# A change to a kernel

A Trainium2 kernel in raw Bass. Each change is traced through the code before it is run; then its result is given, and at the end why.

## The inputs

From the reference program:

~~~python
D_MODEL = 1024
BATCH = 1
SEQ = 1024
DEPTH = 2
DEC_BATCH = 8
DEC_SEQ = 4
PAST_LEN = 1024
PAGE_SIZE = 128
N_MIXERS = 2
N_SWA_LAYERS = (DEPTH + 1) // 2
N_MLA_LAYERS = DEPTH // 2
SWA_HEADS = 16
SWA_KV_HEADS = 4
SWA_GROUP = SWA_HEADS // SWA_KV_HEADS
SWA_HEAD_DIM = 64
WINDOW = 128
SWA_BLOCK = WINDOW
MLA_HEADS = 16
MLA_Q_LORA = 384
MLA_KV_LORA = 256
MLA_NOPE = 64
MLA_ROPE = 32
MLA_V = 64
MLA_Q_BLOCK = 128
ROPE_THETA = 10000.0
N_GROUPS = 8
EXPERTS_PER_GROUP = 8
N_EXPERTS = N_GROUPS * EXPERTS_PER_GROUP
TOP_K = 2
D_EXPERT = 256
MOE_BLOCK = 128
RMS_EPS = 1e-6
NEG_INF = -1e30
kernel_name = 'hybrid_swa_mla_hmoe_step'
~~~

The reference program's inputs, by name, type and shape:

~~~text
x_prompt: float32 [1, 1024, 1024]
x_sample: float32 [8, 4, 1024]
cache_swa_k: float32 [1, 8, 128, 4, 64]
cache_swa_v: float32 [1, 8, 128, 4, 64]
cache_mla_latent: float32 [1, 80, 128, 256]
cache_mla_krope: float32 [1, 80, 128, 32]
page_table: int32 [8, 8]
norm_attn: float32 [2, 1024]
norm_ffn: float32 [2, 1024]
norm_final: float32 [1024]
swa_w_qkv: float32 [1, 1024, 1536]
swa_b_qkv: float32 [1, 1536]
swa_sinks: float32 [1, 16]
swa_w_o: float32 [1, 1024, 1024]
swa_b_o: float32 [1, 1024]
mla_w_dqkv: float32 [1, 1024, 672]
mla_norm_q: float32 [1, 384]
mla_norm_kv: float32 [1, 256]
mla_w_uq: float32 [1, 384, 1536]
mla_w_uk: float32 [1, 256, 16, 64]
mla_w_uv: float32 [1, 256, 16, 64]
mla_w_o: float32 [1, 1024, 1024]
moe_w_group: float32 [2, 1024, 8]
moe_b_group: float32 [2, 8]
moe_w_expert: float32 [2, 1024, 64]
moe_b_expert: float32 [2, 64]
moe_w_gate: float32 [2, 64, 1024, 256]
moe_w_up: float32 [2, 64, 1024, 256]
moe_w_down: float32 [2, 64, 256, 1024]
~~~

## The kernel

This version passes the check below. Parts that the changes do not touch are left out, as marked.

~~~python
from contextlib import ExitStack
import numpy as np
import concourse.bass as bass
from concourse import mybir
F32 = mybir.dt.float32
I32 = mybir.dt.int32
ACT = mybir.ActivationFunctionType
ALU = mybir.AluOpType
AX = mybir.AxisListType
P = 128
D = 1024
SEQ = 1024
NB = 8
NT = 4
NS = NB * NT
PT = SEQ // P
TILES = PT + 1
ROWS = TILES * P
KC = D // P
# ... lines 20 to 23 left out
WIN = 128
QKV = (HEADS + 2 * KVH) * HD
KVW = KVH * HD
QL = 384
KVL = 256
NOPE = 64
ROPE = 32
QD = NOPE + ROPE
DQ = QL + KVL + ROPE
PAGE = 128
PAGES = 8
NG = 8
EPG = 8
NE = NG * EPG
DE = 256
# ... lines 39 to 43 left out
RING = 3
EPS = 1e-6
NEG = -1e30
SLOPES = [2.0 ** (-8.0 * h / HEADS) for h in range(1, HEADS + 1)]
PAD_ROW = 4096
def shape_constants():
# ... lines 50 to 55 left out
    first = np.where(ok & (k >= WIN), -dist, NEG)
    sb = np.zeros((P, WIN + NT))
# ... lines 58 to 103 left out
def wait_if(eng, sem, n):
    if not isinstance(n, int) or n > 0:
        eng.wait_ge(sem, n)
def wait_apart(eng, sem, n, passed):
    eng.wait_ge(sem, n)
    eng.sem_inc(passed, 1)
class Chain:
    def __init__(self, eng, sem, per_tile=0):
        self.eng, self.sem, self.per_tile, self.base, self.n = eng, sem, per_tile, 0, 0
    def tile(self, t):
        self.base, self.n = t * self.per_tile, 0
    def link(self, ins):
        self.n += 1
        ins.then_inc(self.sem, 1)
        self.eng.wait_ge(self.sem, self.base + self.n)
# ... lines 119 to 122 left out
class Phase:
    def __init__(self, nc, stack, tag):
        self.nc, self.stack, self.tag, self.taken = nc, stack, tag, []
        stack.callback(self.release)
# ... lines 127 to 133 stand in the diff
        return self.stack.enter_context(self.nc.psum_tensor(self.tag + name, shape, dt))
    def sem(self, name):
        self.taken.append(self.nc.alloc_semaphore(self.tag + name))
        return self.taken[-1]
    def sems(self, name, n):
        return [self.sem(f"{name}{i}") for i in range(n)]
def setup_phase(nc, io, dram, cst):
    with ExitStack() as stack:
        c = Phase(nc, stack, "s_")
        zeros = c.sb("zeros", [P, 2 * D])
        loaded, zeroed, stored = c.sem("loaded"), c.sem("zeroed"), c.sem("stored")
        block = stack.enter_context(nc.Block())
# ... lines 146 to 152 left out
        def _(eng):
# ... lines 154 to 157 left out
            eng.dma_start(dram["x0"][NS:P, :], zeros[0:pad, 0:D]).then_inc(stored, 16)
            eng.dma_start(dram["x0"][0:NS, :], io["x_sample"].rearrange("b t d -> (b t) d")).then_inc(stored, 16)
            eng.wait_ge(stored, 48)
        @block.vector
        def _(eng):
            eng.memset(zeros[:], 0.0).then_inc(zeroed, 1)
            eng.memset(cst["ones"][:], 1.0).then_inc(zeroed, 1)
def swa_attention_phase(nc, io, dram, cst, space, outer):
# ... lines 166 to 169 left out
    with ExitStack() as stack:
        c = Phase(nc, stack, "a_")
        gain = c.sb("gain", [P, D])
# ... lines 173 to 182 left out
        cache_in = c.sem("cache_in")
# ... lines 184 to 188 left out
        with ExitStack() as inner:
# ... lines 190 to 206 left out
            w_in, small_in = c.sems("w_in", 3), c.sem("small_in")
            x_in = c.sems("x_in", 2)
            sq_done, ms_done, rms_done, h_done = (c.sem(n) for n in ("sq_done", "ms_done", "rms_done", "h_done"))
            t_made, t_done = c.sem("t_made"), c.sem("t_done")
            qkv_made, q_done, kv_done, klast_done = c.sem("qkv_made"), c.sem("q_done"), c.sem("kv_done"), c.sem("klast_done")
            s_made, s_done, p_done = c.sem("s_made"), c.sem("s_done"), c.sem("p_done")
            pT_made, pT_done, o_made, o_done = (c.sem(n) for n in ("pT_made", "pT_done", "o_made", "o_done"))
            es_in, es_done, rden_done = c.sem("es_in"), c.sem("es_done"), c.sem("rden_done")
            chain, kv_out = c.sem("chain"), c.sem("kv_out")
# ... lines 216 to 226 left out
            def _(eng):
                xp = io["x_prompt"][0].rearrange("(t p) d -> t p d", p=P)
                eng.dma_start(x[:, 0, :], xp[0]).then_inc(x_in[0], 16)
                wv = io["swa_w_qkv"][0].rearrange("(p c) n -> p c n", c=KC)
                for n in (2, 0, 1):
                    for k in range(0, KC, 2):
                        cols = slice(512 * n, 512 * n + 512)
                        eng.dma_start(w[:, k:k + 2, cols], wv[:, k:k + 2, cols]).then_inc(w_in[n], 16)
                    if n == 2:
                        eng.dma_start(x[:, 1, :], xp[1]).then_inc(x_in[1], 16)
                for t in range(2, TILES):
# ... lines 238 to 242 left out
                    eng.wait_ge(h_done, t - 1)
                    eng.dma_start(x[:, t % 2, :], xp[t] if t < PT else dram["x0"][:]).then_inc(x_in[t % 2], 16)
# ... lines 245 to 250 left out
            def _(eng):
                eng.dma_start(gain[:], io["norm_attn"][0:1, :].partition_broadcast(P)).then_inc(small_in, 16)
                eng.dma_start(bias[:], io["swa_b_qkv"].partition_broadcast(P)).then_inc(small_in, 16)
                eng.dma_start(sink[:], io["swa_sinks"].partition_broadcast(P)).then_inc(small_in, 16)
# ... lines 255 to 566 left out
def swa_sample_attention(nc, io, dram, cst, oT_all, w_o, stack, q, klast, v, sink, cached, ps_t, ps_q, ps_s, ps_p, ps_o):
# ... lines 568 to 570 left out
    with ExitStack() as inner:
# ... lines 572 to 586 left out
        flat = ps_o[:].rearrange("p a j -> p (a j)")
        banks = [ps_s[:, n // 2, n % 2, :] for n in range(4)]
        block = inner.enter_context(nc.Block())
# ... lines 590 to 614 left out
        def _(eng):
# ... lines 616 to 640 left out
            for half in range(2):
# ... lines 642 to 644 left out
                eng.tensor_copy(pnT[:, 4 * half:4 * half + 4].rearrange("p b r -> p (b r)"), (flat if half else ps_q[:])[0:NT]).then_inc(pT_done, 1)
# ... lines 646 to 703 left out
def tail_phase(nc, io, dram, cst, layer, space, lg, gates):
    ident = cst["ident"]
    T = TILES
    ORDER = [0, PT] + list(range(1, PT))
    oT_all, xr, w_o, misc = space["oT"], space["xr"], space["w_o"], space["misc"]
    x = xr[:, 0:2 * D].rearrange("p (s d) -> p s d", s=2)
    gain = xr[:, 2 * D:3 * D]
    x1 = misc[:, 0:2 * D].rearrange("p (s d) -> p s d", s=2)
    b_out, junk = misc[:, 2 * D:3 * D], misc[:, 3 * D:4 * D]
    b_o = io["swa_b_o"]
    with ExitStack() as stack:
        c = Phase(nc, stack, f"m{layer}_")
        w = space["ring"]
        wr = c.sb("wr", [P, KC, NG + NE])
        b_r = c.sb("b_r", [P, NG + NE])
        ss = c.sb("ss", [P, 2, 2])
        ms, rms, rstd = (c.sb(n, [P, 2, 1]) for n in ("ms", "rms", "rstd"))
        xg = c.sb("xg", [P, 3, D])
# ... lines 722 to 727 stand in the diff
        rows_i = c.sb("rows_i", [P, NCOL], I32)
        toks_i = c.sb("toks_i", [P, NCOL], I32)
# ... lines 730 to 738 left out
        wide = c.sb("wide", [P, NG, EPG])
# ... lines 740 to 759 left out
        ps_x = c.ps("ps_x", [P, D])
        ps_gu = c.ps("ps_gu", [P, 2, 2, DE])
# ... lines 762 to 768 stand in the diff
             "yo_made", "biased", "x1_done", "sq_done", "ms_done", "rms_done", "ho_done", "hoT_made", "hoT_done", "r_made", "r_done",
             "oh_done", "cum_made", "tbl_in", "tbl_made", "toks_done", "rows_done", "exp_in", "exp_done", "chain"))
        gu_in, down_in = c.sems("gu_in", RING), c.sems("down_in", RING)
        xg_in, y_out = c.sems("xg_in", 3), c.sems("y_out", 2)
        (xT_made, xT_done, gu_made, act_done, h_done, hT_made, hT_done, y_made, y0_done, y1_done, ov_in, ov_made, over_done) = (
            c.sem(n) for n in ("xT_made", "xT_done", "gu_made", "act_done", "h_done", "hT_made", "hT_done",
                               "y_made", "y0_done", "y1_done", "ov_in", "ov_made", "over_done"))
        (v_w_in, v_x_in, v_y_out, v_ix, v_xT_made, v_xT_done, v_gu_made, v_act_done, v_h_done, v_hT_made, v_hT_done, v_y_made,
         v_y_done, v_passed) = (c.sem("v_" + n) for n in (
# ... lines 778 to 791 stand in the diff
            with eng.If(n > 0):
                body(0)
# ... lines 794 to 798 left out
        def _(eng):
            def load_gate_up(k):
                for s in range(2):
                    for n, src in enumerate((wg, wu)):
                        eng.dma_start(w[:, k % RING, s, n, :], src[2 * k + s]).then_inc(gu_in[k % RING], 16)
            def load_down(k):
                for s in range(2):
                    eng.dma_start(w[:, k % RING, s, 2, :], wd[2 * k + s]).then_inc(down_in[k % RING], 16)
            def load_parts(k, parts):
                for s, n in parts:
                    eng.dma_start(w[:, k % RING, s, n, :], (wg, wu, wd)[n][2 * k + s]).then_inc((down_in if n == 2 else gu_in)[k % RING], 16)
            def load_x(i):
                t = ORDER[i]
                if layer:
                    src = rows("x_attn")[t]
                else:
                    src = dram["x0"] if t == PT else prompt[t]
                eng.dma_start(x[:, i % 2, :], src).then_inc(x_in[i % 2], 16)
            def overflow(j):
                for s in range(2):
                    e = eng.value_load(over_i[0:1, bass.ds(j + s * OVPAIRS, 1)], min_val=0, max_val=NE - 1)
                    for n, src in enumerate((wg, wu, wd)):
                        eng.dma_start(w[:, EPAIRS % RING, s, n, :], src[e]).then_inc(v_w_in, 16)
# ... lines 822 to 832 stand in the diff
            eng.wait_ge(ho_done, T)
            eng.wait_ge(x1_out[0], 16 * 5)
            eng.wait_ge(x1_out[1], 16 * 4)
            load_parts(1, ((0, 0), (0, 1), (1, 0), (0, 2)))
            load_parts(2, ((1, 0), (1, 1), (1, 2)))
            for k in range(RING, EPAIRS):
                eng.wait_ge(gu_made, k - RING + 1)
                load_gate_up(k)
                eng.wait_ge(y_made, k - RING + 1)
                load_down(k)
            eng.wait_ge(y_made, EPAIRS - RING + 1)
            each_overflow(eng, overflow)
        @block.gpsimd
        def _(eng):
# ... lines 847 to 852 left out
            def gather_over(tok):
                eng.indirect_dma_start(out=xo[:], out_offset=None, in_=dram["normed"],
                                       in_offset=bass.IndirectOffsetOnAxis(ap=tok, axis=0),
                                       bounds_check=SEQ + NS - 1, oob_is_err=False).then_inc(v_x_in, 16)
            def overflow(j):
# ... lines 858 to 862 left out
                eng.indirect_dma_start(out=dram["expert_rows"], out_offset=bass.IndirectOffsetOnAxis(ap=row, axis=0),
                                       in_=y[:, 0, :], in_offset=None,
# ... lines 865 to 871 stand in the diff
            eng.wait_ge(wiped, 2)
            eng.wait_ge(h_out[0], 16 * 5)
# ... lines 874 to 877 left out
            for k in range(EPAIRS):
# ... lines 879 to 885 left out
                eng.indirect_dma_start(out=dram["expert_rows"], out_offset=bass.IndirectOffsetOnAxis(ap=rows_i[:, k:k + 1], axis=0),
# ... lines 887 to 889 left out
            eng.wait_ge(v_x_in, 16)
            for u in range(2):
# ... lines 892 to 904 stand in the diff
            for i, t in enumerate(ORDER):
                sl = i % 2
# ... lines 907 to 914 left out
                eng.dma_start(rows("x_ffn")[t], x1[:, sl, :]).then_inc(x1_out[sl], 16)
                eng.wait_ge(ms_done, i + 1)
                eng.activation(rms[:, sl, :], ms[:, sl, :], ACT.Sqrt).then_inc(rms_done, 1)
                eng.wait_ge(ho_done, i + 1)
                eng.dma_start(rows("normed")[t], y[:, sl, :]).then_inc(h_out[sl], 16)
# ... lines 920 to 933 left out
            def overflow(j):
                eng.wait_ge(v_xT_made, j + 1)
                eng.copy(xT[:, 0], ps_x[:].rearrange("p (c j) -> p c j", c=KC)).then_inc(v_xT_done, 1)
# ... lines 937 to 942 stand in the diff
                if k:
                    eng.wait_ge(h_done, k)
                eng.activation(act[:], ps_gu[:, k % 2, 0, :], ACT.Silu).then_inc(act_done, 1)
                if k + 1 < EPAIRS:
# ... lines 947 to 952 stand in the diff
                eng.wait_ge(x1_out[1], 16 * 4)
                eng.dma_start(space["x_last"], dram["x_ffn"].rearrange("(t p) d -> p t d", p=P)).then_inc(last_in, 16)
# ... lines 955 to 962 stand in the diff
            link = ch.link
            eng.memset(xg[:], 0.0).then_inc(wiped, 1)
            eng.memset(xo[:], 0.0).then_inc(wiped, 1)
# ... lines 966 to 968 left out
            link(eng.tensor_scalar(pre[:, 0, :], par64[:], 0.5, None, ALU.mult))
# ... lines 970 to 976 stand in the diff
                else:
                    eng.wait_ge(x_in[i % 2], 16 * (i // 2) + 16)
                if i >= 2:
                    eng.wait_ge(x1_out[i % 2], 16 * (i // 2))
# ... lines 981 to 996 left out
            def norm(i):
# ... lines 998 to 1005 left out
                if i >= 2:
# ... lines 1007 to 1012 stand in the diff
                link(eng.tensor_reduce(top, src, AX.X, ALU.max))
# ... lines 1014 to 1017 left out
                else:
# ... lines 1019 to 1024 stand in the diff
                first_of_max(lg[:, t, 0:NG], gmax[:, t:t + 1], ohg[:], cst["valid"][:, t:t + 1] if t == PT else None)
                link(eng.tensor_tensor(wide[:], lg[:, t, NG:].rearrange("p (g e) -> p g e", g=NG),
                                       ohg[:].unsqueeze(2).to_broadcast([P, NG, EPG]), ALU.mult))
# ... lines 1028 to 1031 left out
                link(eng.tensor_tensor(oh[:, t].rearrange("p k (g e) -> p k g e", g=NG),
                                       ohg[:].unsqueeze(1).unsqueeze(3).to_broadcast([P, 2, NG, EPG]),
                                       oh12[:].unsqueeze(2).to_broadcast([P, 2, NG, EPG]), ALU.mult))
# ... lines 1035 to 1170 left out
            def gated(k):
# ... lines 1172 to 1174 left out
                eng.tensor_tensor(h[:, k % 2], act[:], ps_gu[:, k % 2, 1, :], ALU.mult).then_inc(h_done, 1)
# ... lines 1176 to 1205 left out
        def _(eng):
# ... lines 1207 to 1236 left out
            def count(i):
                eng.wait_ge(oh_done, 2 * i + 1)
                wait_if(eng, tbl_in, 4 * i)
                eng.matmul(ps_c[:, 0:NE], cst["before"][:], ohs[:, i, :], start=True, stop=False)
                ins = eng.matmul(ps_c[:, 0:NE], cst["ones"][:], pre[:, i, :], start=False, stop=True)
                if i == T - 1:
                    eng.wait_ge(oh_done, 2 * T)
                    ins = eng.matmul(ps_c[:, NE:2 * NE], cst["ones"][:], pre[:, T, :], start=True, stop=True)
                ins.then_inc(cum_made, 1)
# ... lines 1246 to 1250 left out
            for i, t in enumerate(ORDER):
                if t == PT:
                    project_sample(i)
                    ho_turn(i - 1)
                    route(i - 1)
# ... lines 1256 to 1262 stand in the diff
                    project(i, 1, range(2))
                    route(i - 1)
# ... lines 1265 to 1267 left out
                if i:
                    count(i - 1)
# ... lines 1270 to 1272 left out
            count(T - 1)
# ... lines 1274 to 1281 left out
            def h_turn(k):
                eng.wait_ge(h_done, k + 1)
# ... lines 1284 to 1301 left out
            def down_pair(k):
                eng.wait_ge(hT_done, k + 1)
                eng.wait_ge(down_in[k % RING], 32 * (k // RING) + 32)
# ... lines 1305 to 1307 left out
                down(k % RING).then_inc(y_made, 1)
# ... lines 1309 to 1312 left out
            def overflow(j):
# ... lines 1314 to 1327 left out
                down(EPAIRS % RING).then_inc(v_y_made, 1)
# ... lines 1329 to 1331 left out
            for k in range(EPAIRS):
                eng.wait_ge(xT_done, k + 1)
                eng.wait_ge(gu_in[k % RING], 64 * (k // RING) + 64)
                if k >= 2:
                    eng.wait_ge(h_done, k - 1)
                for i in range(KC):
                    ins = gate_up(xT[:, k % 2], ps_gu[:, k % 2], k % RING, i)
# ... lines 1339 to 1347 left out
            h_turn(EPAIRS - 1)
            down_pair(EPAIRS - 1)
# ... lines 1350 to 1356 stand in the diff
    ORDER = [PT] + list(range(PT))
# ... lines 1358 to 1371 stand in the diff
        a = c.sb("a", [P, DQ])
        cq = c.sb("cq", [P, QL])
        cqT = c.sb("cqT", [P, 3, P])
        ckv = c.sb("ckv", [P, 2, KVL])
# ... lines 1376 to 1379 left out
        ps_t = c.ps("ps_t", [P, D])
        ps_a = c.ps("ps_a", [P, 2, 512])
# ... lines 1382 to 1388 stand in the diff
         cT_made, cT_done, q_made, q_done, qr_done, qT_made, qT_done, chain) = (c.sem(n) for n in (
             "x2_done", "sq_done", "ms_done", "rms_done", "h_done", "hT_made", "hT_done", "a_made", "a_done", "sq2_done", "ms2_done",
             "rms2_done", "c_done", "cT_made", "cT_done", "q_made", "q_done", "qr_done", "qT_made", "qT_done", "chain"))
        rows = lambda name: dram[name].rearrange("(t p) d -> t p d", p=P)
        count = lambda i: NS if ORDER[i] == PT else P
        place = lambda i: slice(P * ORDER[i], P * ORDER[i] + count(i))
# ... lines 1395 to 1397 left out
            return 4 + i
        block = stack.enter_context(nc.Block())
# ... lines 1400 to 1412 stand in the diff
            for i in range(2, T):
                eng.wait_ge(h_done, i - 1)
                eng.wait_ge(x2_out[i % 2], 16 * (i // 2))
                load(i)
            eng.wait_ge(wv_in, 16)
        @block.gpsimd
        def _(eng):
            lat = io["o_mla_latent_prompt"][0, 0].rearrange("(t p) d -> t p d", p=P)
            rot = io["o_mla_krope_prompt"][0, 0].rearrange("(t p) d -> t p d", p=P)
            for i, t in enumerate(ORDER):
# ... lines 1423 to 1429 left out
                    eng.dma_start(rot[t], kr[:, sl, :]).then_inc(c_out[sl], 16)
            eng.wait_ge(c_out[0], 32 * 5)
# ... lines 1432 to 1440 stand in the diff
                eng.wait_ge(x2_done, i + 1)
                eng.dma_start(rows("x_attn")[ORDER[i]], x[:, sl, :]).then_inc(x2_out[sl], 16)
# ... lines 1443 to 1445 left out
                eng.activation(rms[:, 0:1], ms[:, 0:1], ACT.Sqrt).then_inc(rms_done, 1)
# ... lines 1447 to 1450 left out
            def latents_in(i):
# ... lines 1452 to 1456 left out
                else:
                    eng.copy(a[:, 0:512], ps_a[:, 0, :]).then_inc(a_done, 1)
                    eng.copy(a[:, 512:DQ], ps_a[:, 1, 0:KB]).then_inc(a_done, 1)
            def squares(i):
# ... lines 1461 to 1463 left out
                eng.activation(junk[0:r, 0:QL], a[0:r, 0:QL], ACT.Square, accum_out=ss[0:r, 1:2]).then_inc(sq2_done, 1)
                eng.wait_ge(sq2_done, 2 * i + 1)
                eng.activation(junk[0:r, 0:KVL], a[0:r, QL:QL + KVL], ACT.Square, accum_out=ss[0:r, 2:3]).then_inc(sq2_done, 1)
                eng.wait_ge(ms2_done, i + 1)
                eng.activation(rms[0:r, 1:3], ms[0:r, 1:3], ACT.Sqrt).then_inc(rms2_done, 1)
            def latents_out(i):
# ... lines 1470 to 1472 left out
                eng.copy(cqT[:, :, 0:r], ps_c[:, 0:QL].rearrange("p (c j) -> p c j", c=3)[:, :, 0:r]).then_inc(cT_done, 1)
                eng.copy(krT[NOPE:QD, place(i)], ps_c[0:ROPE, QL:QL + r]).then_inc(cT_done, 1)
                for k in range(2):
                    eng.copy(cT[:, k, place(i)], ps_a[:, 1, KB + P * k:KB + P * k + r]).then_inc(cT_done, 1)
            def q_out(i):
                eng.wait_ge(q_made, i + 1)
                wait_if(eng, qT_made, 2 * i)
                flat = q[:].rearrange("p h d -> p (h d)")
                if ORDER[i] == PT:
                    for j in range(4):
                        eng.activation(flat[0:NS, CB * j:CB * j + CB], ps_q[NS * j:NS * j + NS, 0, 0:CB], ACT.Copy, scale=SC).then_inc(q_done, 1)
                else:
                    eng.activation(flat, ps_q[:].rearrange("p a b -> p (a b)"), ACT.Copy, scale=SC).then_inc(q_done, 1)
            def qT_copy(i, half):
# ... lines 1487 to 1491 left out
                if half:
                    eng.wait_ge(qT_done, 2 * i + 2)
                    eng.dma_start(qh[ORDER[i]][:, :, 0:r], qT[:, :, 0:r]).then_inc(qT_out, 16)
# ... lines 1495 to 1520 left out
            eng.wait_ge(x2_out[1], 16 * 4)
# ... lines 1522 to 1534 stand in the diff
                eng.wait_ge(rms_done, i + 1)
# ... lines 1536 to 1542 stand in the diff
                lo, hi = src[:, :, 0:16], src[:, :, 16:32]
                for n, (part, f) in enumerate(((lo, cos), (hi, sin), (hi, cos), (lo, sin))):
# ... lines 1545 to 1550 left out
            def rotate_q(i):
                eng.wait_ge(q_done, q_total(i))
                v = q[0:count(i), :, NOPE:QD]
                rotate(i, v, v, HEADS, qr_done)
            def latents(i):
# ... lines 1556 to 1558 left out
                eng.tensor_scalar(ms[0:r, 2:3], ss[0:r, 2:3], 1.0 / KVL, EPS, ALU.mult, ALU.add).then_inc(ms2_done, 1)
# ... lines 1560 to 1582 left out
        def _(eng):
            def h_turn(i):
                eng.wait_ge(h_done, i + 1)
# ... lines 1586 to 1605 left out
            def queries(i, ns):
                eng.wait_ge(cT_done, 4 * i + 4)
                if i:
                    eng.wait_ge(q_done, q_total(i - 1))
                for n in ns:
                    for k in range(3):
                        ins = eng.matmul(ps_q[:, n, :], cqT[:, k, :], wq[:, k, 512 * n:512 * n + 512], start=k == 0, stop=k == 2)
                    if n == 2:
                        ins.then_inc(q_made, 1)
# ... lines 1615 to 1621 left out
            def c_turn(i):
# ... lines 1623 to 1628 left out
                eng.transpose(ps_c[0:ROPE, QL:QL + r], kr[0:r, sl, :], ident[0:r, 0:r])
# ... lines 1630 to 1632 left out
            def q_turn(i, half):
                r = count(i)
                eng.wait_ge(qr_done, i + 1)
                eng.wait_ge(hT_done, min(i + 3, T))
                wait_if(eng, qT_done, 2 * i + half)
                for hh in range(8):
# ... lines 1639 to 1645 stand in the diff
                else:
                    latents(i, 0)
# ... lines 1648 to 1652 left out
                if i == 1:
                    eng.wait_ge(wq_in, 16 * 3)
                    queries_sample(0)
                elif i:
                    queries(i - 1, (0,))
                if i + 1 < T:
                    h_turn(i + 1)
# ... lines 1660 to 1668 stand in the diff
    GROUPS = ((7, 0, 6, 1), (5, 2, 4, 3))
    PLACE = {6: 0, 7: 1, 0: 2, 1: 3, 2: 0, 3: 1, 4: 2, 5: 3}
# ... lines 1671 to 1692 left out
    with ExitStack() as stack:
# ... lines 1694 to 1707 left out
        wk_in, rot_in, ahead_in = c.sem("wk_in"), c.sem("rot_in"), c.sem("ahead_in")
        q_in = c.sems("q_in", 2)
        (v_made, v_done, kn_made, kn_done, s_made, nm_done, p_done, pT_half, pT_made, pT_done, pT2_done, rden_done, rd_made, rd_done,
         chain) = (
            c.sem(n) for n in ("v_made", "v_done", "kn_made", "kn_done", "s_made", "nm_done", "p_done", "pT_half",
                               "pT_made", "pT_done", "pT2_done", "rden_done", "rd_made", "rd_done", "chain"))
        o_made, o_done = c.sems("o_made", 2), c.sems("o_done", 2)
        block = stack.enter_context(nc.Block())
        @block.sync
        def _(eng):
            eng.dma_start(wk[:], io["mla_w_uk"][0].rearrange("(c p) h d -> p c (h d)", p=P)).then_inc(wk_in, 16)
            for b in range(2):
                for s in range(2):
                    eng.dma_start(kT[NOPE:QD, b, s, :], krT[NOPE:QD, 0:SEQ]).then_inc(rot_in, 16)
            for cc in range(PAIRS):
                if cc >= 2:
                    eng.wait_ge(s_made, NU * (cc - 1))
                eng.dma_start(qT[:, cc % 2], dram["q_heads"][2 * cc:2 * cc + 2, :, 0:SEQ].rearrange("h d s -> d h s")).then_inc(q_in[cc % 2], 16)
# ... lines 1726 to 1927 left out
def mla_sample_phase(nc, io, dram, cst, cT, krT, c_sample, oT_all, w_uv, w_uk, ahead, w_o):
# ... lines 1929 to 1937 left out
    with ExitStack() as stack:
# ... lines 1939 to 1968 left out
        block = stack.enter_context(nc.Block())
# ... lines 1970 to 2068 left out
        def _(eng):
# ... lines 2070 to 2113 left out
            for i in range(BP):
                eng.wait_ge(tA_done, (TURNED - 2) * (i + 1))
                eng.wait_ge(tD_done, 2 * (i + 1))
                flat = lambda ap: ap.rearrange("p h t -> p (h t)")
# ... lines 2118 to 2168 left out
def final_phase(nc, io, dram, cst, gates, space):
    ident = cst["ident"]
    T = TILES
    count = lambda t: NS if t == PT else P
    with ExitStack() as stack:
        c = Phase(nc, stack, "f_")
        x, gain = space["x_last"], space["gain_last"]
        yr = space["ring"][:].rearrange("p a s n f -> p (a s n f)")[:, 6 * KC * DE:6 * KC * DE + 2 * T * D].rearrange("p (t k d) -> p t k d", t=T, k=2)
# ... lines 2177 to 2180 left out
        chain, y_in, stored = c.sem("chain"), c.sems("y_in", T), c.sem("stored")
        w_done, made, x3_done, sq_done, ms_done, rms_done, y_done = (c.sem(n) for n in (
            "w_done", "made", "x3_done", "sq_done", "ms_done", "rms_done", "y_done"))
        block = stack.enter_context(nc.Block())
        ys = dram["expert_rows"].rearrange("(t p k) d -> t p k d", p=P, k=2)
        prompt = io["o_y_prompt"][0].rearrange("(t p) d -> t p d", p=P)
        @block.sync
        def _(eng):
            for t in range(T):
                r = count(t)
                eng.dma_start(yr[0:r, t], ys[t, 0:r]).then_inc(y_in[t], 16)
# ... lines 2192 to 2198 left out
        def _(eng):
            for t in range(T):
# ... lines 2201 to 2205 left out
                eng.activation(rms[0:r, t:t + 1], ms[0:r, t:t + 1], ACT.Sqrt).then_inc(rms_done, 1)
        @block.vector
        def _(eng):
            ch = Chain(eng, chain)
            for t in range(T):
                for k in range(2):
                    eng.tensor_scalar(weights[:, t, k, :], ident[:], gates[:, k, t:t + 1], None, ALU.mult).then_inc(w_done, 1)
# ... lines 2213 to 2239 left out
OUTPUTS = [
# ... lines 2241 to 2243 left out
    ("o_mla_latent_prompt", (1, 1, SEQ, KVL)), ("o_mla_krope_prompt", (1, 1, SEQ, ROPE)),
    ("o_mla_latent_sample", (1, NB, NT, KVL)), ("o_mla_krope_sample", (1, NB, NT, ROPE)),
]
def reserve_rows(nc, outer, layer):
    right = lambda n, sh: outer.enter_context(nc.sbuf_tensor(n, sh, F32, side="right"))
    return {"oT": right(f"oT_all{layer}", [P, KC, ROWS])}
def reserve_projection(nc, outer, space, layer):
    space["w_o"] = outer.enter_context(nc.sbuf_tensor(f"w_o{layer}", [P, KC, D], F32, side="right"))
# ... lines 2252 to 2263 stand in the diff
        "x_attn": nc.dram_tensor("x_attn", (ROWS, D), F32).ap(),
        "x_ffn": nc.dram_tensor("x_ffn", (ROWS, D), F32).ap(),
        "normed": nc.dram_tensor("normed", (ROWS, D), F32).ap(),
        "expert_rows": nc.dram_tensor("expert_rows", (2 * ROWS, D), F32).ap(),
        "q_heads": nc.dram_tensor("q_heads", (HEADS, QD, ROWS), F32).ap(),
        "o_sample": nc.dram_tensor("o_sample", (NB, NT, HEADS, HD), F32).ap(),
    }
    with ExitStack() as stack:
        c = Phase(nc, stack, "")
        cst = {
            "ident": c.sb("ident", [P, P]), "before": c.sb("before", [P, P]), "iota": c.sb("iota", [P, P]),
            "ones": c.sb("ones", [P, P]), "causal": c.sb("causal", [P, P]),
            "rope": c.sb("rope", [P, TILES, 2, ROPE // 2]), "valid": c.sb("valid", [P, TILES]),
            "aid": c.sb("aid", [P, TILES]), "rank": c.sb("rank", [P, EPG]),
        }
        lg = c.sb("lg", [P, TILES, NG + NE])
        gates = c.sb("gates", [P, 2, TILES])
        setup_phase(nc, io, dram, cst)
        for layer in range(2):
            with ExitStack() as outer:
                space = reserve_rows(nc, outer, layer)
                if layer == 0:
                    swa_attention_phase(nc, io, dram, cst, space, outer)
                else:
                    with ExitStack() as lat:
                        a = lambda n, sh: lat.enter_context(nc.sbuf_tensor(n, sh, F32))
                        cT, krT, c_sample = a("cT", [P, 2, ROWS]), a("krT", [QD, ROWS]), a("c_sample", [NS, KVL])
# ... lines 2291 to 2302 stand in the diff
INPUTS = [
    "x_prompt", "x_sample", "cache_swa_k", "cache_swa_v", "cache_mla_latent", "cache_mla_krope", "page_table",
    "norm_attn", "norm_ffn", "norm_final", "swa_w_qkv", "swa_b_qkv", "swa_sinks", "swa_w_o", "swa_b_o",
    "mla_w_dqkv", "mla_norm_q", "mla_norm_kv", "mla_w_uq", "mla_w_uk", "mla_w_uv", "mla_w_o",
    "moe_w_group", "moe_b_group", "moe_w_expert", "moe_b_expert", "moe_w_gate", "moe_w_up", "moe_w_down",
# ... lines 2308 to 2314 left out
    io = {}
    for name, a in arrays.items():
        io[name] = nc.dram_tensor(name, a.shape, mybir.dt.from_np(a.dtype), kind="ExternalInput").ap()
    for name, shape in OUTPUTS:
        io[name] = nc.dram_tensor(name, shape, F32, kind="ExternalOutput").ap()
# ... lines 2320 to 2322 left out
~~~

## The check

Each version is built for the chip and then run in the instruction-level simulator with its race detector on. The run must end, and the outputs must be finite and agree with the reference within bounds. A version can fail by a data race, a semaphore race, a deadlock, NaN or inf, wrong values, a read of memory that it has not written, or a refusal by the build. The simulator fills memory that was never written with NaN and refuses most reads of bytes that still belong to an earlier tile.

## Change 1, to the kernel above

~~~diff
--- before.py
+++ after.py
@@ -127,7 +127,7 @@
     def release(self):
         if self.taken:
             self.nc.clear_and_free_semaphores(self.taken)
-            self.nc.all_engine_barrier()
+            self.nc.all_engine_barrier(sem_only=True)
     def sb(self, name, shape, dt=F32):
         return self.stack.enter_context(self.nc.sbuf_tensor(self.tag + name, shape, dt))
     def ps(self, name, shape, dt=F32):
@@ -722,6 +722,7 @@
         xo = c.sb("xo", [P, D])
         xT = c.sb("xT", [P, 2, KC, P])
         act = c.sb("act", [P, DE])
+        table_row = c.sb("table_row", [P, 1])
         h = c.sb("h", [P, 2, DE])
         hT = c.sb("hT", [P, 2, P])
         y = c.sb("y", [P, 2, D])
@@ -762,7 +763,7 @@
         ps_h = c.ps("ps_h", [P, 2, P])
         ps_v = c.ps("ps_v", [P, 512])
         ps_r, ps_c = ps_gu[:, 0, 0, 0:NG + NE], ps_gu[:, 1, 0, :]
-        small_in, wiped = c.sem("small_in"), c.sem("wiped")
+        norm_in, wr_in, b_r_in, wiped = c.sem("norm_in"), c.sem("wr_in"), c.sem("b_r_in"), c.sem("wiped")
         x_in, x1_out, h_out = c.sems("x_in", 2), c.sems("x1_out", 2), c.sems("h_out", 2)
         (yo_made, biased, x1_done, sq_done, ms_done, rms_done, ho_done, hoT_made, hoT_done, r_made, r_done, oh_done, cum_made,
          tbl_in, tbl_made, toks_done, rows_done, exp_in, exp_done, chain) = (c.sem(n) for n in (
@@ -778,14 +779,14 @@
              "w_in", "x_in", "y_out", "ix", "xT_made", "xT_done", "gu_made", "act_done", "h_done", "hT_made", "hT_done", "y_made",
              "y_done", "passed"))
         last_in = c.sem("last_in")
-        NSMALL = 6 if layer == 0 else 5
+        NORMS = 2 if layer == 0 else 1
         OV_FIRST = 10
         wg = io["moe_w_gate"][layer].rearrange("e (p c) f -> e p (c f)", c=KC)
         wu = io["moe_w_up"][layer].rearrange("e (p c) f -> e p (c f)", c=KC)
         wd = io["moe_w_down"][layer].rearrange("e (p c) n -> e p (c n)", c=2)
         rows = lambda name: dram[name].rearrange("(t p) d -> t p d", p=P)
         prompt = io["x_prompt"][0].rearrange("(t p) d -> t p d", p=P)
-        block = stack.enter_context(nc.Block())
+        block = stack.enter_context(nc.Block(no_gpsimd_drain=True))
         def each_overflow(eng, body):
             eng.wait_ge(over_done, 1)
             n = eng.value_load(over_i[0:1, MAXOV:MAXOV + 1], min_val=0, max_val=OVPAIRS)
@@ -822,11 +823,12 @@
                 wait_apart(eng, v_y_out, 16 * j + 16, v_passed)
             load_x(0)
             load_x(1)
-            load_gate_up(0)
-            load_down(0)
             for i in range(2, T):
                 eng.wait_ge(x1_done, 2 * i - 2)
                 load_x(i)
+                if i == 2:
+                    load_gate_up(0)
+                    load_down(0)
             eng.wait_ge(yo_made, 2 * T)
             load_parts(1, ((1, 1), (1, 2)))
             load_parts(2, ((0, 0), (0, 1), (0, 2)))
@@ -865,7 +867,7 @@
                                        bounds_check=2 * (SEQ + NS) - 1, oob_is_err=False).then_inc(v_y_out, 16)
                 wait_apart(eng, v_y_out, 16 * j + 16, v_passed)
             if layer == 0:
-                eng.wait_ge(small_in, 16 * NSMALL)
+                eng.wait_ge(norm_in, 16 * NORMS)
                 for i in range(T):
                     eng.wait_ge(x_in[i % 2], 16 * (i // 2) + 16)
                     eng.tensor_tensor(x[:, i % 2, :], x[:, i % 2, :], b_out, ALU.add).then_inc(biased, 1)
@@ -892,13 +894,14 @@
                 eng.wait_ge(y_out[u], 16 * (EPAIRS // 2))
         @block.scalar
         def _(eng):
-            eng.dma_start(gain, io["norm_ffn"][layer:layer + 1, :].partition_broadcast(P)).then_inc(small_in, 16)
             if layer == 0:
-                eng.dma_start(b_out, b_o.partition_broadcast(P)).then_inc(small_in, 16)
-            eng.dma_start(wr[:, :, 0:NG], io["moe_w_group"][layer].rearrange("(p c) n -> p c n", c=KC)).then_inc(small_in, 16)
-            eng.dma_start(wr[:, :, NG:], io["moe_w_expert"][layer].rearrange("(p c) n -> p c n", c=KC)).then_inc(small_in, 16)
-            eng.dma_start(b_r[:, 0:NG], io["moe_b_group"][layer:layer + 1, :].partition_broadcast(P)).then_inc(small_in, 16)
-            eng.dma_start(b_r[:, NG:], io["moe_b_expert"][layer:layer + 1, :].partition_broadcast(P)).then_inc(small_in, 16)
+                eng.dma_start(b_out, b_o.partition_broadcast(P)).then_inc(norm_in, 16)
+            eng.dma_start(gain, io["norm_ffn"][layer:layer + 1, :].partition_broadcast(P)).then_inc(norm_in, 16)
+            eng.dma_start(wr[:, :, 0:NG], io["moe_w_group"][layer].rearrange("(p c) n -> p c n", c=KC)).then_inc(wr_in, 16)
+            eng.dma_start(wr[:, :, NG:], io["moe_w_expert"][layer].rearrange("(p c) n -> p c n", c=KC)).then_inc(wr_in, 16)
+            eng.dma_start(b_r[:, 0:NG], io["moe_b_group"][layer:layer + 1, :].partition_broadcast(P)).then_inc(b_r_in, 16)
+            eng.dma_start(b_r[:, NG:], io["moe_b_expert"][layer:layer + 1, :].partition_broadcast(P)).then_inc(b_r_in, 16)
+            eng.activation(table_row[:], cst["ones"][:, 0:1], ACT.Sqrt)
             def hoT_out(i):
                 eng.wait_ge(hoT_made, i + 1)
                 eng.copy(xT[:, 0], ps_x[:].rearrange("p (c j) -> p c j", c=KC)).then_inc(hoT_done, 1)
@@ -937,6 +940,14 @@
                 eng.wait_ge(v_gu_made, j + 1)
                 eng.activation(act[:], ps_gu[:, 0, 0, :], ACT.Silu).then_inc(v_act_done, 1)
                 wait_apart(eng, v_y_out, 16 * j + 16, v_passed)
+            def next_stage():
+                n = space["next"]
+                eng.dma_start(n["x"][:, 0, :], rows("x_ffn")[PT]).then_inc(last_in, 16)
+                eng.dma_start(n["gain"], io["norm_attn"][1:2, :].partition_broadcast(P)).then_inc(last_in, 16)
+                eng.dma_start(n["w"], io["mla_w_dqkv"][0].rearrange("(p c) n -> p c n", c=KC)).then_inc(last_in, 16)
+                eng.dma_start(n["gain_q"], io["mla_norm_q"].partition_broadcast(P)).then_inc(last_in, 16)
+                eng.dma_start(n["gain_kv"], io["mla_norm_kv"].partition_broadcast(P)).then_inc(last_in, 16)
+                eng.dma_start(n["x"][:, 1, :], rows("x_ffn")[0]).then_inc(last_in, 16)
             xT_out(0)
             for k in range(EPAIRS):
                 eng.wait_ge(gu_made, k + 1)
@@ -947,6 +958,10 @@
                     xT_out(k + 1)
                 if k:
                     y_copy(k - 1)
+            if layer == 0:
+                eng.wait_ge(x1_out[0], 16 * 5)
+                eng.wait_ge(x1_out[1], 16 * 4)
+                next_stage()
             y_copy(EPAIRS - 1)
             if layer:
                 eng.wait_ge(x1_out[0], 16 * 5)
@@ -955,8 +970,7 @@
                 eng.dma_start(space["gain_last"], io["norm_final"].rearrange("(a d) -> a d", a=1).partition_broadcast(P)).then_inc(last_in, 16)
             eng.wait_ge(h_done, EPAIRS)
             each_overflow(eng, overflow)
-            if layer:
-                eng.wait_ge(last_in, 32)
+            eng.wait_ge(last_in, 32 if layer else 96)
         @block.vector
         def _(eng):
             ch = Chain(eng, chain)
@@ -970,7 +984,6 @@
             link(eng.tensor_scalar(par64[:], par64[:], float(HALF), None, ALU.mult))
             link(eng.tensor_scalar(thr[:], par64[:], float(HALF), None, ALU.add))
             link(eng.tensor_scalar(aid1[:], cst["aid"][:], 1.0, None, ALU.add))
-            eng.wait_ge(small_in, 16 * NSMALL)
             def rows_in(i):
                 if layer == 0:
                     eng.wait_ge(biased, i + 1)
@@ -1007,6 +1020,7 @@
                     eng.wait_ge(h_out[sl], 16 * (i // 2))
                     eng.wait_ge(hoT_made, i - 1)
                 eng.wait_ge(x1_done, 2 * i + 2)
+                eng.wait_ge(norm_in, 16 * NORMS)
                 eng.scalar_tensor_tensor(out=y[:, sl, :], in0=x1[:, sl, :], scalar=rstd[:, sl, :],
                                          in1=gain, op0=ALU.mult, op1=ALU.mult).then_inc(ho_done, 1)
             def first_of_max(src, top, out, mask):
@@ -1019,6 +1033,7 @@
                     link(eng.tensor_scalar(out, sc[:], smax[:], mask, ALU.is_equal, ALU.mult))
             def choose(i):
                 t = ORDER[i]
+                eng.wait_ge(b_r_in, 32)
                 eng.wait_ge(r_made, i + 1)
                 eng.tensor_tensor(lg[:, t, :], ps_r, b_r[:], ALU.add).then_inc(r_done, 1)
                 eng.wait_ge(r_done, i + 1)
@@ -1256,7 +1271,7 @@
                 elif i == 0:
                     project(i, 0)
                     project(i, 1)
-                    eng.wait_ge(small_in, 16 * NSMALL)
+                    eng.wait_ge(wr_in, 32)
                 else:
                     project(i, 0)
                     ho_turn(i - 1)
@@ -1350,7 +1365,7 @@
             eng.wait_ge(y0_done, EPAIRS)
             eng.wait_ge(y1_done, EPAIRS)
             each_overflow(eng, overflow)
-def mla_projection_phase(nc, io, dram, cst, gates, cT, krT, c_sample, w_uv):
+def mla_projection_phase(nc, io, dram, cst, gates, cT, krT, c_sample, w_uv, first_at):
     ident = cst["ident"]
     SC = float(QD) ** -0.5
     T = TILES
@@ -1358,14 +1373,15 @@
     CA, CB = DQ // 4, HEADS * QD // 4
     with ExitStack() as stack:
         c = Phase(nc, stack, "p_")
-        w = c.sb("w", [P, KC, DQ])
         wq = c.sb("wq", [P, 3, HEADS * QD])
-        gain = c.sb("gain", [P, D])
-        gain_q = c.sb("gain_q", [P, QL])
-        gain_kv = c.sb("gain_kv", [P, KVL])
-        x = c.sb("x", [P, 2, D])
+        c.sb("below", [P, (first_at - nc.sbuf_base) // 4 // 8 * 8])
+        first = c.sb("first", [P, FIRST])
+        assert nc.sbuf_base == first_at + 4 * FIRST, (nc.sbuf_base, first_at)
+        parts = first_parts(first[:])
+        w, gain, gain_q, gain_kv, x = (parts[n] for n in ("w", "gain", "gain_q", "gain_kv", "x"))
         yr = c.sb("yr", [P, 2, 2, D])
         junk = c.sb("junk", [P, D])
+        table_row = c.sb("table_row", [P, 1])
         ss, ms, rms, rstd = (c.sb(n, [P, 3]) for n in ("ss", "ms", "rms", "rstd"))
         h = c.sb("h", [P, D])
         hT = c.sb("hT", [P, KC, P])
@@ -1382,7 +1398,7 @@
         ps_q = c.ps("ps_q", [P, 3, 512])
         ps_c = c.ps("ps_c", [P, 512])
         KB = DQ - 512
-        w_in, wq_in, wv_in, small_in = c.sem("w_in"), c.sem("wq_in"), c.sem("wv_in"), c.sem("small_in")
+        wq_in, wv_in = c.sem("wq_in"), c.sem("wv_in")
         x_in, c_out = c.sems("x_in", 2), c.sems("c_out", 2)
         x2_out, qT_out = c.sems("x2_out", 2), c.sem("qT_out")
         (x2_done, sq_done, ms_done, rms_done, h_done, hT_made, hT_done, a_made, a_done, sq2_done, ms2_done, rms2_done, c_done,
@@ -1400,13 +1416,14 @@
         @block.sync
         def _(eng):
             ys = dram["expert_rows"].rearrange("(t p k) d -> t p k d", p=P, k=2)
+            def load_expert_rows(i):
+                r = count(i)
+                eng.dma_start(yr[0:r, i % 2], ys[ORDER[i], 0:r]).then_inc(x_in[i % 2], 16)
             def load(i):
                 eng.dma_start(x[:, i % 2, :], rows("x_ffn")[ORDER[i]]).then_inc(x_in[i % 2], 16)
-                eng.dma_start(yr[:, i % 2], ys[ORDER[i]]).then_inc(x_in[i % 2], 16)
-            load(0)
-            for k in range(KC):
-                eng.dma_start(w[:, k, :], io["mla_w_dqkv"][0].rearrange("(p c) n -> p c n", c=KC)[:, k, :]).then_inc(w_in, 16)
-            load(1)
+                load_expert_rows(i)
+            load_expert_rows(0)
+            load_expert_rows(1)
             for k in range(3):
                 eng.dma_start(wq[:, k, :], io["mla_w_uq"][0].rearrange("(c p) n -> p c n", p=P)[:, k, :]).then_inc(wq_in, 16)
             eng.dma_start(w_uv[:], io["mla_w_uv"][0].rearrange("(c p) h d -> p c (h d)", p=P)).then_inc(wv_in, 16)
@@ -1432,9 +1449,7 @@
             eng.wait_ge(c_out[1], 32 * 4)
         @block.scalar
         def _(eng):
-            eng.dma_start(gain[:], io["norm_attn"][1:2, :].partition_broadcast(P)).then_inc(small_in, 16)
-            eng.dma_start(gain_q[:], io["mla_norm_q"].partition_broadcast(P)).then_inc(small_in, 16)
-            eng.dma_start(gain_kv[:], io["mla_norm_kv"].partition_broadcast(P)).then_inc(small_in, 16)
+            eng.activation(table_row[:], cst["ones"][:, 0:1], ACT.Sqrt)
             qh = dram["q_heads"].rearrange("h d (t p) -> t d h p", p=P)
             def norm(i):
                 sl = i % 2
@@ -1522,13 +1537,12 @@
         @block.vector
         def _(eng):
             ch = Chain(eng, chain)
-            eng.wait_ge(small_in, 48)
             def norm(i):
-                sl, t = i % 2, ORDER[i]
-                eng.wait_ge(x_in[sl], 32 * (i // 2) + 32)
-                ch.link(eng.scalar_tensor_tensor(out=x[:, sl, :], in0=yr[:, sl, 0, :], scalar=gates[:, 0, t:t + 1], in1=x[:, sl, :],
+                sl, t, r = i % 2, ORDER[i], count(i)
+                eng.wait_ge(x_in[sl], 32 * (i // 2) + 16)
+                ch.link(eng.scalar_tensor_tensor(out=x[0:r, sl, :], in0=yr[0:r, sl, 0, :], scalar=gates[0:r, 0, t:t + 1], in1=x[0:r, sl, :],
                                                  op0=ALU.mult, op1=ALU.add))
-                eng.scalar_tensor_tensor(out=x[:, sl, :], in0=yr[:, sl, 1, :], scalar=gates[:, 1, t:t + 1], in1=x[:, sl, :],
+                eng.scalar_tensor_tensor(out=x[0:r, sl, :], in0=yr[0:r, sl, 1, :], scalar=gates[0:r, 1, t:t + 1], in1=x[0:r, sl, :],
                                          op0=ALU.mult, op1=ALU.add).then_inc(x2_done, 1)
                 eng.wait_ge(sq_done, i + 1)
                 eng.tensor_scalar(ms[:, 0:1], ss[:, 0:1], 1.0 / D, EPS, ALU.mult, ALU.add).then_inc(ms_done, 1)
@@ -1536,7 +1550,7 @@
                 ch.link(eng.reciprocal(rstd[:, 0:1], rms[:, 0:1]))
                 wait_if(eng, hT_made, i)
                 eng.scalar_tensor_tensor(out=h[:], in0=x[:, sl, :], scalar=rstd[:, 0:1],
-                                         in1=gain[:], op0=ALU.mult, op1=ALU.mult).then_inc(h_done, 1)
+                                         in1=gain, op0=ALU.mult, op1=ALU.mult).then_inc(h_done, 1)
             def rotate(i, src, dst, heads, out_sem):
                 r, t = count(i), ORDER[i]
                 cos, sin = (cst["rope"][0:r, t:t + 1, n, :].to_broadcast([r, heads, ROPE // 2]) for n in range(2))
@@ -1639,7 +1653,6 @@
                     ins = eng.transpose(ps_t[0:QD, P * hh:P * hh + r], q[0:r, 8 * half + hh, :], ident[0:r, 0:r])
                 ins.then_inc(qT_made, 1)
             h_turn(0)
-            eng.wait_ge(w_in, 16 * KC)
             for i in range(T):
                 if ORDER[i] == PT:
                     latents_sample(i)
@@ -1660,9 +1673,11 @@
                 if i >= 2:
                     queries(i - 1, (1, 2))
                 c_turn(i)
+            queries(T - 1, (0,))
             q_turn(T - 2, 0)
+            queries(T - 1, (1,))
             q_turn(T - 2, 1)
-            queries(T - 1, (0, 1, 2))
+            queries(T - 1, (2,))
             q_turn(T - 1, 0)
             q_turn(T - 1, 1)
 def mla_prompt_phase(nc, io, dram, cst, cT, krT, oT_all, w_uv, wk, ahead):
@@ -2252,12 +2267,23 @@
 def reserve_norms(nc, outer, space, layer):
     right = lambda n, sh: outer.enter_context(nc.sbuf_tensor(n, sh, F32, side="right"))
     space["xr"], space["misc"] = right(f"xr{layer}", [P, 3 * D]), right(f"misc{layer}", [P, 4 * D])
+FIRST = KC * DQ + D + QL + KVL + 2 * D
+def first_parts(flat):
+    ends = [0]
+    for n in (KC * DQ, D, QL, KVL, 2 * D):
+        ends.append(ends[-1] + n)
+    w, gain, gain_q, gain_kv, x = (flat[:, a:b] for a, b in zip(ends, ends[1:]))
+    return {"w": w.rearrange("p (c n) -> p c n", c=KC), "gain": gain, "gain_q": gain_q, "gain_kv": gain_kv,
+            "x": x.rearrange("p (s d) -> p s d", s=2)}
 def reserve_ring(nc, outer, space, layer):
     outer.enter_context(nc.sbuf_tensor(f"first{layer}", [P, 2 * 3 * KC * DE], F32, side="right"))
-    space["ring"] = nc.alloc_sbuf_tensor_at(f"ring{layer}", [P, RING, 2, 3, KC * DE], F32, offset=nc.sbuf_top)
+    first_at = nc.sbuf_top
+    space["ring"] = nc.alloc_sbuf_tensor_at(f"ring{layer}", [P, RING, 2, 3, KC * DE], F32, offset=first_at)
     flat = space["ring"][:].rearrange("p a s n f -> p (a s n f)")
     space["x_last"] = flat[:, 0:TILES * D].rearrange("p (t d) -> p t d", t=TILES)
     space["gain_last"] = flat[:, TILES * D:TILES * D + D]
+    space["next"] = first_parts(flat)
+    return first_at
 def build(nc, io):
     dram = {
         "x0": nc.dram_tensor("x0", (P, D), F32).ap(),
@@ -2291,12 +2317,12 @@
                         w_uv, w_uk = a("w_uv", [P, 2, HEADS * HD]), a("w_uk", [P, 2, HEADS * NOPE])
                         ahead = {"qn": a("qn", [P, HEADS // 2, NS]), "qr": a("qr", [QD, HEADS, NS]), "mask": a("mask", [P, NB // 2, NS])}
                         ahead["table"] = lat.enter_context(nc.sbuf_tensor("table", [1, NB * PAGES], I32))
-                        mla_projection_phase(nc, io, dram, cst, gates, cT, krT, c_sample, w_uv)
+                        mla_projection_phase(nc, io, dram, cst, gates, cT, krT, c_sample, w_uv, first_at)
                         mla_prompt_phase(nc, io, dram, cst, cT, krT, space["oT"], w_uv, w_uk, ahead)
                         reserve_projection(nc, outer, space, layer)
                         mla_sample_phase(nc, io, dram, cst, cT, krT, c_sample, space["oT"], w_uv, w_uk, ahead, space["w_o"])
                 reserve_norms(nc, outer, space, layer)
-                reserve_ring(nc, outer, space, layer)
+                first_at = reserve_ring(nc, outer, space, layer)
                 tail_phase(nc, io, dram, cst, layer, space, lg, gates)
                 if layer:
                     final_phase(nc, io, dram, cst, gates, space)
~~~

### Trace

1. Hunks in order.
 - `release` ends with `all_engine_barrier(sem_only=True)`.
 - Tail: `table_row` [P,1] is added.
 - `small_in` becomes `norm_in`, `wr_in`, `b_r_in`; `NSMALL` becomes `NORMS`.
 - The tail's Block takes `no_gpsimd_drain=True`.
 - Loads of pair 0 move behind `load_x(2)`.
 - Waits move in gpsimd, vector and PE; scalar's small loads are reordered, followed by a Sqrt.
 - `next_stage` makes six loads into `space["next"]`, in ring bytes, with a closing `last_in` wait.
 - Projection: `first` at `first_at` replaces five tensors, and `table_row` is added. `w_in` and `small_in` go, slot-0/1 `x` loads go, and `x_in` thresholds and row counts change.
 - PE's last `queries` is split. `first_parts` is new, and `reserve_ring` returns an address.

2. Barrier and Block. `stack.callback(self.release)` is registered in Phase's constructor, before the tensors and the Block, so it runs after Block exit. Does anything remain in flight at the clear? In the tail, gpsimd's printed DMAs are covered by `v_x_in`, the final `y_out[u]` waits and, for overflow, `wait_apart(eng, v_y_out, ...)`. Its visible compute, the bias add, posts `biased`, which vector waits for in `rows_in`. Lines 847-852 and 858-862 are left out. The missing gpsimd drain therefore leaves no printed access open. Between clear and barrier no engine instruction is issued, so a semaphore-only barrier has nothing to drain. What Block exit itself emits is not printed.

3. Split semaphores, layer 0. `norm_in` receives `b_out` and `gain`, 32. Gpsimd waits 16*2 before reading `b_out`, and vector waits 32 before `in1=gain`. In layer 1 only `gain` is loaded, giving 16 = 16*1, and the gpsimd branch is skipped. `wr_in`: two loads, 32. PE waits at i=0 (t=0, the `elif i == 0` arm), and `route(0)` first comes at i=1, later in PE's program. `b_r_in`: two loads, 32, waited in `choose` just before `b_r[:]` is read. Every threshold is the full total, so the DMA page's partial-count trap does not arise.

4. Pair 0's later loading. At i=2 sync waits `x1_done` 2, met by tile 0 alone, then loads `x` slot 0 and pair 0. PE waits `gu_in[0]` 64 and `down_in[0]` 32. Does tile 0 need slot 0? It needs `w_o` and `oT`, so there is no cycle.

5. Ring geometry. A slot is 2*3*8*256 = 12288 floats, 49152 bytes; three make 147456. Above the `first{layer}` reservation lie misc 16384, xr 12288, w_o 32768 and oT 8*1152*4 = 36864, sum 98304, exactly two slots. Slot 0 is thus the reservation itself. FIRST = 5376+1024+384+256+2048 = 9088 floats, 36352 bytes, which stays inside slot 0.

6. Is slot 0 free when `next_stage` is issued? `EPAIRS` is left out; NE=64 in pairs of two gives 32. Slot 0 holds k = 0, 3, ..., 30; k=31 is in slot 1 and overflow in 32%3 = 2. Scalar's trip k=31 waits `gu_made` 32, then calls `y_copy(30)`. The body of `y_copy` is left out, but copying that result requires `y_made` 31, whose increment sits on the last matmul of `down(0)`. The tensor page says matmuls complete in program order, so all PE reads of slot 0 are over. Sync has no load to slot 0 after k=30, and PE saw that one land. The write is ordered.

7. `next_stage` sources. `x_ffn` is stored by scalar itself: five stores on slot 0 (i=0,2,4,6,8) and four on slot 1, and the waits are 80 and 64. Issue order alone would not suffice; these waits do. The x halves get rows PT and 0, equal to projection's ORDER[0] and ORDER[1]. Six loads give 96, awaited after overflow. In layer 1 there are two loads, 32.

8. Does `first` land on those bytes? Layer 1's oT occupies the top 36864 bytes. With the SBUF page's about 208 KiB usable, and counted from the bottom of that, `first_at` is about 65536. Left side:
 - constants 2560+1152+36+36+32, lg 2592, gates 72: 6480.
 - cT 9216, krT 4608, c_sample 1024, w_uv 8192, w_uk 8192, qn 1024, qr 2048, mask 512, table 256: 35072.
 - wq 18432.

 Sum 59984, with small padding possible. `below` is about 5552 bytes, positive. It is cut to 32-byte multiples and FIRST*4 = 32*1136, so a 32-byte aligned allocator reaches the asserted end. The allocator's rounding is not printed. From first's end to oT remain 147456-36352-36864 = 74240 bytes; yr 16384, junk, h, hT 4096 each, q 6144 and the small buffers fit.

9. Who touches these bytes between the phases? After tail 0 come release, `reserve_rows` and the left allocations, with no instruction that touches them. Bytes are read under the name `p_first` but were written under `ring0`. Physical bytes match through the same `first_parts` splits, and the ring itself already overlays reserved names. The Trainium skill does not say how names are tracked, but in raw Bass the bytes were written and nothing re-fills them on the page. Scalar's `last_in` wait and the phase barrier order the writes before every engine's reads, which closes the removed `w_in` and `small_in` waits.

10. `x_in` by hand. i=0: one load, 16, wait 16. i=1: likewise. i=2: slot 0 gains 32, total 48, wait 32*1+16. i=8: 16+4*32 = 144, wait 32*4+16 = 144. Each is the full total issued so far, as slot i+2 is loaded only after `h_done` i+1.

11. Partial rows. i=0 has r=32: `yr[0:32,0]` is loaded, and both fused ops use 0:32 of x, yr and gates. The norm and `h` still read all of `x`; rows 32-127 come from `x_ffn`'s complete PT tile, whose pads descend from the zeros of `x0`. They are finite and written. Pad rows now lack expert terms, yet projection's steps from `squares` on use count NS. From i=1 r is 128.

12. The Sqrt rows. `cst["ones"]` is set in setup. SBUF [P,1] input and output are legal on ScalarE, nobody reads `table_row`, and ACT is FIFO. The later Sqrts remain valid.

13. PE's split. Could `queries(8,(0,))` before `q_turn(7,0)` deadlock? It waits `cT_done` 36 and `q_done` q_total(7). `c_turn(8)` has already been issued, and `q_out(7)` needs `q_made` 8 from the loop's last `queries(7,(1,2))` and `qT_made` 14, from turns through tile 6. The danger is scalar performing `qT_copy(7,0)` before `latents_out(8)`. Scalar's order is in left-out 1495-1520, so this cannot be closed from print. The loop itself places `queries(i-1,(0,))` ahead of `queries(i-1,(1,2))`, with both turns of i-2 before them, which does not show whether latents out come first. `ps_q` banks are read by `q_out(7)` before any rewrite, since `q_done` covers it; turns use `ps_t`. `q_made` is incremented once, at n==2.

14. Weighing. No printed line yields a fault. The riskiest access is `next_stage` writing slot 0 and its reading as `first`; `y_copy(30)` and `eng.wait_ge(last_in, 32 if layer else 96)` close it. Residual risks are the exact-address assert and scalar's hidden order in step 13. The forecast is a pass.

Verdict before the run: it passes the check (chance of passing: 77 in 100).

### Result

The version read memory that it had not written, or went out of bounds.

~~~text
RuntimeError: Attempt to read data for sbuf tensor p_first (id: 142) accessed memory that's potentially conflicting with
  - ring0_3545 (line 2281, 
~~~

## Trying a fix

The message refuses a read through `p_first` (id 142) of bytes held by `ring0_3545`; line 2281 is the ring's allocation line in `reserve_ring`. It is cut after that number. In layer 0, `next_stage` fills `w`, `gain`, `gain_q`, `gain_kv` and two `x` rows through `space["next"]`, views of `ring0`. Projection then builds `parts = first_parts(first[:])`, the same addresses under another tensor, and reads them before writing them as `p_first`. Step 9 dismissed this: equal bytes do not transfer ownership. The change's `parts` line set it off. The repair must read through the tensor that wrote; `x_last`, `gain_last` and `yr` in `final_phase` already do. Passing the layer-0 views keeps the early loads, while `p_first` remains the reservation that keeps other tensors off.

~~~diff
--- before.py
+++ after.py
@@ -1366,5 +1366,5 @@
             eng.wait_ge(y1_done, EPAIRS)
             each_overflow(eng, overflow)
-def mla_projection_phase(nc, io, dram, cst, gates, cT, krT, c_sample, w_uv, first_at):
+def mla_projection_phase(nc, io, dram, cst, gates, cT, krT, c_sample, w_uv, first_at, parts):
     ident = cst["ident"]
     SC = float(QD) ** -0.5
@@ -1376,7 +1376,6 @@
         wq = c.sb("wq", [P, 3, HEADS * QD])
         c.sb("below", [P, (first_at - nc.sbuf_base) // 4 // 8 * 8])
-        first = c.sb("first", [P, FIRST])
+        c.sb("first", [P, FIRST])
         assert nc.sbuf_base == first_at + 4 * FIRST, (nc.sbuf_base, first_at)
-        parts = first_parts(first[:])
         w, gain, gain_q, gain_kv, x = (parts[n] for n in ("w", "gain", "gain_q", "gain_kv", "x"))
         yr = c.sb("yr", [P, 2, 2, D])
@@ -2284,5 +2283,5 @@
     space["gain_last"] = flat[:, TILES * D:TILES * D + D]
     space["next"] = first_parts(flat)
-    return first_at
+    return first_at, space["next"]
 def build(nc, io):
     dram = {
@@ -2318,10 +2317,10 @@
                         ahead = {"qn": a("qn", [P, HEADS // 2, NS]), "qr": a("qr", [QD, HEADS, NS]), "mask": a("mask", [P, NB // 2, NS])}
                         ahead["table"] = lat.enter_context(nc.sbuf_tensor("table", [1, NB * PAGES], I32))
-                        mla_projection_phase(nc, io, dram, cst, gates, cT, krT, c_sample, w_uv, first_at)
+                        mla_projection_phase(nc, io, dram, cst, gates, cT, krT, c_sample, w_uv, first_at, early)
                         mla_prompt_phase(nc, io, dram, cst, cT, krT, space["oT"], w_uv, w_uk, ahead)
                         reserve_projection(nc, outer, space, layer)
                         mla_sample_phase(nc, io, dram, cst, cT, krT, c_sample, space["oT"], w_uv, w_uk, ahead, space["w_o"])
                 reserve_norms(nc, outer, space, layer)
-                first_at = reserve_ring(nc, outer, space, layer)
+                first_at, early = reserve_ring(nc, outer, space, layer)
                 tail_phase(nc, io, dram, cst, layer, space, lg, gates)
                 if layer:
~~~

All five parts are now written and read through `ring0`, later `x` loads included, so no read meets another tensor's bytes. `p_first` stays allocated but unwritten, like `first0` beneath the ring; space totals, the address assert and every semaphore count are unchanged. The risk is a fault that the refusal hid, chiefly scalar's order around PE's split `queries`, in lines left out. A read of `ring0` beneath a newer reservation is a smaller risk. A pass is likely. Chance of passing: 83 in 100.

The patched version passed the check.

The run confirms that reading through the writing tensor satisfies the check, and that scalar's hidden order does not deadlock PE's split `queries` in the simulator; the patched version was not run on a chip. Addresses, loads and waits are unchanged, so the patch only quiets the check by naming the owner. It gives up no overlap and no part of the change. No hunk was tested alone, so none is proven by itself.

## Why change 1 failed

The deciding rule is the check's: most reads may not meet bytes that still belong to an earlier tile, and ownership goes by tensor. Before the change, projection loaded these operands itself through the tensors it then read.

A chip has no tensor names. The assert fixes the address, scalar waits for all six loads, and the barrier at the end of the phase holds the other engines until then. By the full-count rule of the Trainium skill's page "DMA: Bandwidth & Descriptors" the data has landed. Only the checker objects, as far as the printed code shows.

The trace in hindsight. Step 9 went wrong. It saw the right pair of names, then closed it with "Physical bytes match" and with the ring overlaying reserved names. That precedent does not fit: what is loaded through the ring is read through the ring, and the printed code never reads `first{layer}`, which is a reservation, whereas `p_first` was read. The check itself states the ownership rule. Comparing the loads into `n["w"]` and its siblings with `first_parts(first[:])` would have shown a fresh tensor whose `w` and gains nothing writes.

Step 14 named this access as the riskiest, but offered only ordering waits, which cannot change ownership, so its sentence "No printed line yields a fault" was false. Its two residual risks, the address assert and scalar's order in step 13, did not materialise in the patched version's run.

Step 6 said PE's reads of slot 0 "are over" after `y_made` 31; that rests on the unprinted body of `y_copy`. Scalar's `eng.wait_ge(gu_made, k + 1)` does not settle it from print, because the places in PE's loop where `gu_made` is incremented and `down_pair` is called are left out. The sizes in steps 5 and 8 recount correctly: 36352 bytes for `FIRST` and, before padding, 59984 on the left. The 5552 bytes for `below` are an upper estimate, because padding reduces them.

To carry over. When two tensors lie on the same bytes, check that each read goes through the tensor that last wrote them, because this simulator tracks ownership by tensor and a matching address with a semaphore wait does not satisfy it.
